# A change to a kernel

A Trainium2 kernel in raw Bass. Each change is traced through the code before it is run; then its result is given, and at the end why.

## The inputs

From the reference program:

~~~python
D_MODEL = 1024
BATCH = 1
SEQ = 512
DEPTH = 1
DEC_BATCH = 8
DEC_SEQ = 1
PAST_LEN = 2048
PAGE_SIZE = 128
HEAD_DIM = 64
GROUP_WIDTH = D_MODEL // 4
A_HEADS = GROUP_WIDTH // HEAD_DIM
NSA_HEADS = GROUP_WIDTH // HEAD_DIM
DSA_HEADS = GROUP_WIDTH // HEAD_DIM
CONV_CH = GROUP_WIDTH
RWKV_W_RANK = 32
RWKV_A_RANK = 32
RWKV_G_RANK = 64
RWKV_DECAY_SCALE = 0.606531
RWKV_GN_EPS = 64e-5
NSA_CMP_BLOCK = 32
NSA_CMP_HIDDEN = 128
NSA_SEL_BLOCK = 64
NSA_TOPN = 16
NSA_LOCAL_BLOCKS = 2
NSA_WINDOW = 512
DSA_TOPK = 256
IDX_HEADS = 4
IDX_DIM = 32
CONV_K = 3
N_EXPERTS = 32
TOP_K = 4
EXPERT_FF = D_MODEL
SWIGLU_LIMIT = 7.0
SWIGLU_ALPHA = 1.702
MOE_MAX_BLOCK = 256
Q_BLOCK = 128
DN_ALPHA = (2 * DEPTH) ** 0.25
DN_BETA = (8 * DEPTH) ** -0.25
NEG_INF = -1e30
FORCE_SCORE = 1e4
A_COLS = 3 * GROUP_WIDTH + RWKV_W_RANK + RWKV_A_RANK + RWKV_G_RANK
B_COLS = GROUP_WIDTH + 6 * HEAD_DIM + 3 * NSA_HEADS
D_COLS = 3 * CONV_CH
IN_COLS = A_COLS + B_COLS + C_COLS + D_COLS
~~~

The reference program's inputs, by name, type and shape:

~~~text
x_prompt: float32 [1, 512, 1024]
x_sample: float32 [8, 1, 1024]
state_rwkv: float32 [1, 8, 4, 64, 64]
state_rwkv_shift: float32 [1, 8, 896]
cache_nsa_cmp: float32 [1, 160, 128, 2, 64]
cache_nsa_slc: float32 [1, 160, 128, 2, 64]
state_nsa_win: float32 [1, 8, 512, 2, 64]
cache_dsa_kv: float32 [1, 160, 128, 2, 64]
cache_dsa_idx: float32 [1, 160, 128, 32]
state_conv: float32 [1, 8, 2, 256]
page_table: int32 [8, 16]
c_prompt: float32 [1, 1024]
c_sample: float32 [8, 1024]
w_ada: float32 [1, 1024, 6144]
b_ada: float32 [1, 6144]
w_in: float32 [1, 1024, 2864]
w_out: float32 [1, 1024, 1024]
ln1_g: float32 [1, 1024]
ln1_b: float32 [1, 1024]
ln2_g: float32 [1, 1024]
ln2_b: float32 [1, 1024]
rwkv_mu: float32 [1, 896]
rwkv_w0: float32 [1, 256]
rwkv_w2: float32 [1, 32, 256]
rwkv_a0: float32 [1, 256]
rwkv_a2: float32 [1, 32, 256]
rwkv_g2: float32 [1, 64, 256]
rwkv_kk: float32 [1, 4, 64]
rwkv_ka: float32 [1, 4, 64]
rwkv_rk: float32 [1, 4, 64]
rwkv_gn_g: float32 [1, 256]
rwkv_gn_b: float32 [1, 256]
nsa_pe: float32 [1, 32, 2, 64]
nsa_w1: float32 [1, 2, 2048, 128]
nsa_w2: float32 [1, 2, 128, 64]
conv_w: float32 [1, 3, 256]
moe_wr: float32 [1, 1024, 32]
moe_br: float32 [1, 32]
moe_wgu: float32 [1, 32, 1024, 2048]
moe_bgu: float32 [1, 32, 2048]
moe_wd: float32 [1, 32, 1024, 1024]
moe_bd: float32 [1, 32, 1024]
~~~

## The kernel

This version passes the check below. Parts that the changes do not touch are left out, as marked.

~~~python
from contextlib import ExitStack
import numpy as np
import concourse.bass as bass
from concourse import mybir
F32 = mybir.dt.float32
I32 = mybir.dt.int32
U32 = mybir.dt.uint32
ALU = mybir.AluOpType
ACT = mybir.ActivationFunctionType
AX = mybir.AxisListType
ds = bass.ds
D = 1024
KD = D // 128
SEQ, DEC = 512, 8
NTOK = SEQ + DEC
# ... lines 16 to 19 left out
E, TOPK, FF = 32, 4, 1024
# ... lines 21 to 39 left out
def build(nc, io):
    top = ExitStack()
    with top:
# ... lines 43 to 49 left out
        ps = top.enter_context(nc.psum_tensor("ps", [128, 8, 512], F32))
# ... lines 51 to 58 left out
        G["outbuf"] = nc.dram_tensor("outbuf", (MAX_CH * SLOTS, D), F32, kind="Internal").ap()
# ... lines 60 to 96 left out
        for name, shape, dt in (("slot_i", [128, NT + 1, TOPK], I32),
                                ("gateW", [128, NT + 1, TOPK], F32),
                                ("GT", [E, NTOK], F32),
                                ("tab", [1, 2, E + 1], I32),
                                ("rowtok", [128, MAX_CH + AHEAD], I32),
# ... lines 102 to 112 left out
    ps, ident, ones, xh, w_ring = G["ps"], G["ident"], G["ones"], G["xh"], G["w_ring"]
# ... lines 114 to 208 left out
    ps, ident, xh, w_ring, w_in = G["ps"], G["ident"], G["xh"], G["w_ring"], G["w_in"]
# ... lines 210 to 307 left out
    ps, ident, ones = G["ps"], G["ident"], G["ones"]
# ... lines 309 to 885 left out
def block_compress(nc, io, G, ctx, sem, sbt):
    ps, ident = G["ps"], G["ident"]
# ... lines 888 to 905 left out
    r_mm, r_ev, t_mm, h_mm, g_ok, o_mm = (sem(n) for n in ("r_mm", "r_ev", "ct_mm", "ch_mm", "cg_ok", "co_mm"))
    tv_ev, ta_ev, x_ev = sem("ct_ev_v"), sem("ct_ev_a"), sem("cx_ev")
    OUTS = (4, 5, 6, 7)
    with nc.Block() as block:
        @block.sync
        def _(sp):
# ... lines 912 to 918 left out
            for c in range(4):
                sp.wait_ge(r_ev, c + 1)
# ... lines 921 to 927 left out
            sp.wait_ge(r_ev, 5)
# ... lines 929 to 944 left out
        def _(v):
# ... lines 946 to 954 left out
            for c in range(4):
                v.wait_ge(r_mm, c + 1)
                v.tensor_copy(rowsV[:, c].rearrange("p t n -> p (t n)"), ps[:, c % 4, :]).then_inc(r_ev, 1)
# ... lines 958 to 965 left out
            v.sem_inc(r_ev, 1)
# ... lines 967 to 989 left out
        def _(act):
# ... lines 991 to 1005 left out
            act.wait_ge(r_ev, 5)
# ... lines 1007 to 1009 left out
        def _(pe):
# ... lines 1011 to 1023 left out
            pe.wait_ge(r_ev, 5)
# ... lines 1025 to 1066 left out
def block_prompt_attention(nc, io, G, ctx, sem, sbt):
    ps, ident = G["ps"], G["ident"]
# ... lines 1069 to 1107 left out
    with nc.Block() as block:
        @block.sync
        def _(sp):
            sp.wait_ge(zero_ok, 1)
            for r in range(NTOK * TOPK, MAX_CH * SLOTS, 128):
                n = min(128, MAX_CH * SLOTS - r)
                sp.dma_start(G["outbuf"][r:r + n], zero[0:n]).then_inc(zero_st, 16)
            sp.wait_ge(zero_st, 16 * -(-(MAX_CH * SLOTS - NTOK * TOPK) // 128))
# ... lines 1116 to 1335 left out
    ps, ident, ones, mixT = G["ps"], G["ident"], G["ones"], G["mixT"]
# ... lines 1337 to 1732 left out
SLOTS = 32
MAX_CH = (NTOK * TOPK + E * SLOTS) // SLOTS
# ... lines 1735 to 1739 left out
def block_out_router(nc, io, G, ctx, sem, sbt):
    ps, ident, ones, mixT = G["ps"], G["ident"], G["ones"], G["mixT"]
    vlink, alink, plink = G["vlink"], G["alink"], G["plink"]
    slot_i, gateW, GT, tab, rowtok, biasT = (G[n] for n in ("slot_i", "gateW", "GT", "tab", "rowtok", "biasT"))
# ... lines 1744 to 1783 left out
    HI = sbt(ctx, "HI", [128, TOPK, NR, MAX_CH])
# ... lines 1785 to 1789 left out
    with nc.Block() as block:
# ... lines 1791 to 1815 left out
        def _(pe):
# ... lines 1817 to 1865 left out
            for k in range(TOPK):
                for t in range(NR):
                    for c in range(BLK):
                        m = pe.matmul(ps[SLOTS * c:SLOTS * c + SLOTS, 4, 0:MAX_CH], LO[:, k, t], HI[:, k, t],
# ... lines 1870 to 1903 left out
        def _(v):
# ... lines 1905 to 1985 left out
            L(v.tensor_copy(tab[0:1, 0, 0:E + 1], firstc[0:1]))
            L(v.tensor_copy(tab[0:1, 1, 0:E], nch[0:1]))
            L(v.memset(tab[0:1, 1, E:E + 1], 1))
# ... lines 1989 to 2005 left out
            L(TT(kt(HI[:]), iot[:, 0:MAX_CH].unsqueeze(1).broadcast_to((128, TOPK * NR, MAX_CH)), pf(0, MAX_CH), ALU.is_equal))
            v.sem_inc(rv, 1)
            v.wait_ge(rp, 2)
            L(v.memset(rowtok[:, MAX_CH:MAX_CH + AHEAD], 0))
            L(v.tensor_scalar(rowtok[:, 0:MAX_CH], ps[:, 4, 0:MAX_CH], float(BLK), blkf[:, 0:1], ALU.mult, ALU.add))
NQ = 4
OFF = NQ - 1
def block_experts(nc, io, G, ctx, sem, sbt):
    ps, ident, tab, rowtok, biasT = (G[n] for n in ("ps", "ident", "tab", "rowtok", "biasT"))
# ... lines 2015 to 2023 left out
    orow = sbt(ctx, "orow", [128, 256])
# ... lines 2025 to 2030 left out
    v_own, d_mm, r_ev, r_st, act_go = (sem("m_" + n) for n in ("v_own", "d_mm", "r_ev", "r_st", "act_go"))
    rows4 = lambda r: r.rearrange("r (g c) -> g r c", g=BLK)
    with nc.Block() as block:
        @block.sync
        def _(sp):
            def weights(b, e, F=None):
# ... lines 2037 to 2044 left out
                for p in range(2):
                    if F is not None:
                        sp.wait_ge(d_mm, F * 2 + p)
# ... lines 2048 to 2051 left out
            with sp.Fori(0, E // 2 - 1) as i:
                for b in range(2):
                    weights(b, 2 * i + (2 + b), sp.value_load(tab[0:1, 0, ds(2 * i + (1 + b), 1)], min_val=1, max_val=MAX_CH))
        @block.gpsimd
        def _(pool):
            total = pool.value_load(tab[0:1, 0, E:E + 1], min_val=E, max_val=MAX_CH)
# ... lines 2058 to 2062 left out
            with pool.Fori(1, total + 1) as g:
# ... lines 2064 to 2069 left out
        def _(pe):
            def turn_tokens():
                for t in range(2):
                    m = pe.transpose(ps[:, 4, t * 128:(t + 1) * 128], xg[:, t * 128:(t + 1) * 128], ident[:])
                m.then_inc(x_t, 1)
            def gate_up(p, q, b, i, g):
                if p == 0:
                    pe.wait_ge(gu_in[b][q], 16 * i + 16)
                    pe.sem_inc(pe_go, 1)
                if q == 0:
                    pe.wait_ge(gu_ev, 2 * g + p + 1)
                    pe.sem_inc(pe_go, 1)
                for t in range(2):
                    for c in range(BLK):
                        f = (4 * p + c) * 128
                        m = pe.matmul(ps[32 * c:32 * c + 32, p, 0:256].rearrange("r (s n) -> r s n", s=2),
                                      xT[:, t, 32 * q:32 * q + 32], wgu[b][:, 2 * q + t, :, f:f + 128],
                                      start=(q == 0 and t == 0), stop=(q == NQ - 1 and t == 1))
                if q == NQ - 1:
                    m.then_inc(bank_mm, 1)
                elif p == 1:
                    m.then_inc(gu_mm, 1)
            def turn_hidden(p, g):
                pe.wait_ge(gu_ev, 2 * g + p + 3)
                pe.wait_ge(t_rd, 2 * g + p + 1)
                pe.sem_inc(pe_go, 1)
                for s in range(2):
                    m = pe.transpose(ps[:, 2 + p, s * 128:(s + 1) * 128], gs[:, p, s * 128:(s + 1) * 128], ident[:])
                m.then_inc(t_mm, 1)
            def down(p, b, i, g):
                pe.wait_ge(d_in[b][p], 16 * i + 16)
                pe.wait_ge(a_ok, 2 * g + p + 1)
                pe.sem_inc(pe_go, 1)
                for k in range(4 * p, 4 * p + 4):
                    for c in range(BLK):
                        m = pe.matmul(ps[32 * c:32 * c + 32, 6, 0:256], aT[:, k, :], wd[b][:, k, 256 * c:256 * c + 256],
                                      start=(k == 0), stop=(k == KD - 1))
                m.then_inc(d_mm, 1)
            def chunk(b, i, g):
                pe.wait_ge(x_ev, g + 1)
                for q in range(NQ):
                    gate_up(0, q, b, i, g)
                for q in range(NQ):
                    gate_up(1, q, b, i, g)
                    if q == 1:
                        turn_hidden(0, g)
                load_next(2 * i + b + 1)
                pe.wait_ge(x_in, 16 * g + 32)
                pe.sem_inc(pe_go, 1)
                turn_tokens()
                turn_hidden(1, g)
                pe.wait_ge(r_ev, g + 1)
                down(0, b, i, g)
                down(1, b, i, g)
            pe.sem_inc(gu_mm, OFF - 1)
            pe.sem_inc(d_mm, 1)
            pe.wait_ge(x_in, 16)
            turn_tokens()
            entry = [nc.alloc_registers(f"expert_{n}", engines=[pe.engine]) for n in ("first", "chunks")]
            def load_next(e):
                nc.regs_mov(entry[0], pe.value_load(tab[0:1, 0, ds(e, 1)], min_val=0, max_val=MAX_CH))
                nc.regs_mov(entry[1], pe.value_load(tab[0:1, 1, ds(e, 1)], min_val=1, max_val=MAX_N))
            nc.regs_mov(entry[0], 0)
            nc.regs_mov(entry[1], pe.value_load(tab[0:1, 1, 0:1], min_val=1, max_val=MAX_N))
            with pe.Fori(0, E // 2) as i:
                for b in range(2):
                    F0 = pe.snap(entry[0], min_val=0, max_val=MAX_CH - 1)
                    N = pe.snap(entry[1], min_val=1, max_val=MAX_N)
                    with pe.Fori(0, N) as j:
                        chunk(b, i, F0 + j)
        @block.scalar
        def _(act):
            def turned():
                nc.scalar.activation(xT[:].rearrange("p k t -> p (k t)"), ps[:, 4, 0:256], ACT.Copy).then_inc(x_ev, 1)
            def evacuate(p, g):
                act.wait_ge(bank_mm, 2 * g + p + 1)
                nc.scalar.activation(gs[:, p, :], ps[:, p, 0:256], ACT.Copy).then_inc(gu_ev, 1)
            def sigmoid(p, g):
                act.wait_ge(sg_in, 2 * g + p + 1)
                nc.scalar.activation(sg[:, p], hx[:, p, 0:4, :], ACT.Sigmoid, scale=1.702).then_inc(sg_ok, 1)
            def store(g):
# ... lines 2151 to 2157 stand in the diff
            turned()
            evacuate(0, 0)
            sigmoid(0, 0)
            evacuate(1, 0)
            act.wait_ge(x_t, 2)
            turned()
# ... lines 2164 to 2183 stand in the diff
                b = biasT[:, ds(e, 1), 8 * p:8 * p + 8].rearrange("p a c -> p (a c)").unsqueeze(2).broadcast_to((128, 8, SLOTS))
                v.wait_ge(t_mm, q + 1)
                TT(h, ps[:, 2 + p, 0:256].rearrange("p (a n) -> p a n", a=8), b, ALU.add).then_inc(t_rd, 1)
                v.wait_ge(t_rd, q + 3)
                TS(h, h, 7.0, None, ALU.min).then_inc(sg_in, 1)
                v.wait_ge(sg_in, q + 1)
                TS(h[:, 4:8, :], h[:, 4:8, :], -7.0, 1.0, ALU.max, ALU.add).then_inc(v_own, 1)
                v.wait_ge(v_own, 2 * q + 1)
                TT(h[:, 4:8, :], h[:, 4:8, :], h[:, 0:4, :], ALU.mult).then_inc(v_own, 1)
# ... lines 2193 to 2208 stand in the diff
    x1 = sbt(ctx, "x1", [128, NR, D])
    rowsg = sbt(ctx, "rowsg", [128, NR, TOPK, D])
    g2P = sbt(ctx, "g2P", [128, D])
    g2S = sbt(ctx, "g2S", [DEC, D])
    ln2 = sbt(ctx, "ln2", [128, 2, D])
    bd = sbt(ctx, "bd", [E, D])
    st = sbt(ctx, "st9", [128, 2, 6])
    mv = sbt(ctx, "mv9", [128, 2])
    rstd = sbt(ctx, "rstd9", [128, 1])
    x_in9, c_in9, b_in9, y_mm, y_rd, var9, rs9, out_ok, out_st = (sem("f_" + n) for n in (
        "x_in", "c_in", "b_in", "y_mm", "y_rd", "var", "rs", "out_ok", "out_st"))
    g_in = [sem(f"f_g_in{s}") for s in range(NR)]
    order = [NT] + list(range(NT))
    def rows_of(t):
        return 128 if t < NT else DEC
    with nc.Block() as block:
        @block.sync
        def _(sp):
            sp.dma_start(bd[:], io["moe_bd"][0]).then_inc(b_in9, 16)
            sp.dma_start(x1[0:DEC, NT, :], G["x2_dram"][SEQ:NTOK]).then_inc(x_in9, 16)
            sp.dma_start(x1[:, 0:NT, :], G["x2_dram"][0:SEQ].rearrange("(t p) d -> p t d", p=128)).then_inc(x_in9, 16)
            md = G["mod_dram"]
            sp.dma_start(g2P[:], bass.AP(md.tensor, 5 * D, [[0, 128], [1, D]])).then_inc(c_in9, 16)
            sp.dma_start(g2S[:], md[1:9, 5 * D:6 * D]).then_inc(c_in9, 16)
            for i, n in enumerate(("ln2_g", "ln2_b")):
                sp.dma_start(ln2[:, i], bass.AP(io[n].tensor, 0, [[0, 128], [1, D]])).then_inc(c_in9, 16)
            for s, t in enumerate(order):
                sp.wait_ge(out_ok, s + 1)
                if t < NT:
                    sp.dma_start(io["out0"][0, t * 128:(t + 1) * 128], x1[:, t]).then_inc(out_st, 16)
                else:
                    sp.dma_start(io["out1"].rearrange("b s d -> (b s) d"), x1[0:DEC, t]).then_inc(out_st, 16)
            sp.wait_ge(out_st, 16 * NR)
        @block.gpsimd
        def _(pool):
            for s, t in enumerate(order):
                r = rows_of(t)
                for k in range(TOPK):
                    nc.gpsimd.indirect_dma_start(rowsg[0:r, s, k], None, G["outbuf"],
                                                 bass.IndirectOffsetOnAxis(ap=slot_i[0:r, t, k:k + 1], axis=0))\
                        .then_inc(g_in[s], 16)
        @block.tensor
        def _(pe):
            pe.wait_ge(b_in9, 16)
            for s, t in enumerate(order):
                r = rows_of(t)
                if s >= 2:
                    pe.wait_ge(y_rd, s - 1)
                for a in range(2):
                    m = pe.matmul(ps[0:r, 2 * (s % 2) + a, :], GT[:, t * 128:t * 128 + r], bd[:, a * 512:(a + 1) * 512],
                                  start=True, stop=True)
                m.then_inc(y_mm, 1)
        @block.scalar
        def _(act):
            for s, t in enumerate(order):
                act.wait_ge(var9, s + 1)
                act.activation(rstd[0:rows_of(t)], mv[0:rows_of(t), 1:2], ACT.Sqrt).then_inc(rs9, 1)
        @block.vector
        def _(v):
            L = lambda i: vlink(v, i)
            v.wait_ge(x_in9, 32)
            v.wait_ge(c_in9, 64)
            for s, t in enumerate(order):
                r = rows_of(t)
                x = x1[0:r, t]
                y = rowsg[0:r, s, 0]
                half2 = lambda z: z.rearrange("p (a n) -> p a n", a=2)
                v.wait_ge(y_mm, s + 1)
                v.wait_ge(g_in[s], 16 * TOPK)
                L(v.scalar_tensor_tensor(half2(y), half2(y), gateW[0:r, t, 0:1], ps[0:r, 2 * (s % 2):2 * (s % 2) + 2, :],
                                         ALU.mult, ALU.add))
                v.sem_inc(y_rd, 1)
                for k in range(1, TOPK):
                    L(v.scalar_tensor_tensor(y, rowsg[0:r, s, k], gateW[0:r, t, k:k + 1], y, ALU.mult, ALU.add))
                L(v.tensor_tensor(y, y, (g2P if t < NT else g2S)[0:r], ALU.mult))
                L(v.scalar_tensor_tensor(x, x, DN_ALPHA, y, ALU.mult, ALU.add))
                for i in range(2):
                    L(v.bn_stats(st[0:r, i], x[:, i * 512:(i + 1) * 512]))
                L(v.bn_aggr(mv[0:r], st[0:r].rearrange("p a b -> p (a b)")))
                L(v.tensor_scalar(mv[0:r, 1:2], mv[0:r, 1:2], 1e-5, None, ALU.add))
# ... lines 2289 to 2318 left out
~~~

## The check

Each version is built for the chip and then run in the instruction-level simulator with its race detector on. The run must end, and the outputs must be finite and agree with the reference within bounds. A version can fail by a data race, a semaphore race, a deadlock, NaN or inf, wrong values, a read of memory that it has not written, or a refusal by the build. The simulator fills memory that was never written with NaN and refuses most reads of bytes that still belong to an earlier tile.

## Change 1, to the kernel above

~~~diff
--- before.py
+++ after.py
@@ -2151,7 +2151,7 @@
                 act.wait_ge(r_ev, g + 2)
                 act.dma_start(rows4(G["outbuf"][ds(g * SLOTS, SLOTS), :]), orow[:]).then_inc(r_st, 16)
             act.sem_inc(gu_ev, 2)
-            act.sem_inc(r_st, 16)
+            act.sem_inc(r_st, 32)
             nc.scalar.preload_act_table(ACT.Sigmoid)
             total = act.value_load(tab[0:1, 0, E:E + 1], min_val=E, max_val=MAX_CH)
             act.wait_ge(x_t, 1)
@@ -2164,20 +2164,19 @@
             sigmoid(1, 0)
             with act.Fori(1, total) as g:
                 evacuate(0, g)
+                sigmoid(0, g)
                 store(g - 1)
-                sigmoid(0, g)
                 evacuate(1, g)
                 act.wait_ge(x_t, g + 2)
                 turned()
                 sigmoid(1, g)
             store(total - 1)
-            act.wait_ge(r_st, 16 * total + 16)
+            act.wait_ge(r_st, 16 * total + 32)
             act.sem_inc(act_go, 1)
         @block.vector
         def _(v):
             TT, TS = v.tensor_tensor, v.tensor_scalar
             v.sem_inc(t_rd, 2)
-            v.sem_inc(r_ev, 1)
             def activate(p, e, g):
                 q = 2 * g + p
                 h = hx[:, p]
@@ -2193,16 +2192,19 @@
                 v.wait_ge(v_own, 2 * q + 2)
                 v.wait_ge(sg_ok, q + 1)
                 TT(aT[:, 4 * p:4 * p + 4, :], h[:, 4:8, :], sg[:, p], ALU.mult).then_inc(a_ok, 1)
+            def result(g):
+                v.wait_ge(d_mm, 2 * g + 1)
+                v.wait_ge(r_st, 16 * g + 16)
+                v.tensor_copy(orow[:], ps[:, 6, 0:256]).then_inc(r_ev, 1)
             with v.Fori(0, E) as e:
                 F0 = v.value_load(tab[0:1, 0, ds(e, 1)], min_val=0, max_val=MAX_CH - 1)
                 N = v.value_load(tab[0:1, 1, ds(e, 1)], min_val=1, max_val=MAX_N)
                 with v.Fori(0, N) as j:
                     g = F0 + j
                     activate(0, e, g)
+                    result(g)
                     activate(1, e, g)
-                    v.wait_ge(d_mm, 2 * g + 3)
-                    v.wait_ge(r_st, 16 * g + 16)
-                    v.tensor_copy(orow[:], ps[:, 6, 0:256]).then_inc(r_ev, 1)
+            result(v.value_load(tab[0:1, 0, E:E + 1], min_val=E, max_val=MAX_CH))
 def block_combine(nc, io, G, ctx, sem, sbt):
     ps, vlink = G["ps"], G["vlink"]
     slot_i, gateW, GT = G["slot_i"], G["gateW"], G["GT"]
~~~

### Trace

1. The diff, hunk by hunk.
- Scalar setup: the initial credit on `r_st` goes from 16 to 32.
- Scalar loop: `sigmoid(0, g)` now comes before `store(g - 1)`. This touches `hx`, `sg`, `sg_in`, `sg_ok`, `orow`, `r_ev` and `r_st`.
- Scalar tail: the last wait becomes `16 * total + 32`.
- Vector setup: the credit `v.sem_inc(r_ev, 1)` is removed.
- Vector: a new `result(g)` waits on `d_mm` 2g+1 and `r_st` 16g+16, then copies PSUM bank 6, columns 0:256, into `orow` and increments `r_ev`.
- Vector loop: the copy at the chunk's end goes. `result(g)` sits between the two `activate` calls, and one more call follows the loops with g = total.

2. Which chunk does `result(g)` copy? PE starts with `pe.sem_inc(d_mm, 1)`, and each `down` adds 1. After chunks 0..g-1, `d_mm` is 2g+1, so `result(g)` copies chunk g-1. `result(0)` passes on the setup credit alone and copies old content of bank 6. `result(1)` waits for 3, which is chunk 0 complete. The final call waits for 2·total+1, which is chunk total-1 complete. That makes total+1 copies, the first a dummy.

3. `r_ev` values. `result(0)` gives 1, `result(1)` gives 2, `result(g)` gives g+1. `store(g)` waits for g+2, so it follows `result(g+1)`, which holds chunk g: the right rows for `ds(g * SLOTS, SLOTS)`. `store(total - 1)` waits for total+1, which the call after the loop supplies. No store waits for 1, so the dummy content is never stored.

4. Is bank 6 overwritten before it is read? PE runs `pe.wait_ge(r_ev, g + 1)` before `down(0, b, i, g)`. At g=0 it needs the dummy copy done; at g=5 it needs 6, which is `result(5)`, the copy of chunk 4. With the setup credit gone, only copies raise `r_ev`. Both reuse of the bank and the dummy read against the first `down` are therefore ordered.

5. Is `orow` overwritten during a store? `r_st` starts at 32. `result(0)` needs 16 and `result(1)` needs 32, both credit only, and no store has been issued yet. `result(2)` needs 48: `store(0)` complete. In general 16g+16 is 32 + 16(g-1), so stores 0..g-2 are complete. `store(g-1)` needs `r_ev` g+1, which comes from `result(g)` itself, so only one store is in flight and no partial increments of a later DMA can fill the count. The Trainium skill on DMA warns of that mixing when two DMAs share a semaphore; here it cannot occur. The tail waits for 32 + 16·total, all stores.

6. The two `orow` writes by `result(0)` and `result(1)` have no store between them. Are they ordered? `result(1)` waits for `d_mm` 3, from `down(1)` of chunk 0, which follows PE's wait on `r_ev` 1. That closes it through semaphores.

7. The removed end-of-chunk wait, `d_mm` 2g+3, also held back the next chunk's writes to `aT`. Now `activate(0, g)` writes `aT[:, 0:4]` before `result(g)` waits. Can `down(0)` of g-1 still be reading? `activate(0, g)` starts with `v.wait_ge(t_mm, q + 1)`, 2g+1. That increment is on the last transpose of `turn_hidden(0, g)`, which PE issues after `down(1)` of g-1. The tensor engine page of the Trainium skill states that MATMULs start and complete in program order, and that a transpose is a MATMUL. Only LDWEIGHTS is pulled ahead, and `aT` is the stationary operand, but its load precedes the completion of its own matmul. So `t_mm` 2g+1 implies both downs of g-1 finished with `aT`.

8. `aT[:, 4:8]`, written by `activate(1, g)`, comes after `result(g)` has waited on `d_mm` 2g+1. Closed directly.

9. `hx` and `sg` after the removal. The last vector read of `hx[:, 0]` and `sg[:, 0]` for g-1 increments `a_ok`. PE's `down` waits for it, and `t_mm` 2g+1 follows. `sigmoid(0, g)` waits for `sg_in` 2g+1, raised after that. The scalar read of `hx` for g-1 was waited through `sg_ok`. Half 1 goes the same way through `t_mm` 2g+2. Closed.

10. Deadlock, trip g=1. Scalar: `evacuate(0,1)` needs `bank_mm` 3. PE reaches it once `down(1)` of chunk 0 has been issued, needing `a_ok` 2, from `activate(1,0)`, which needs `sigmoid(1,0)` in the prologue. PE then passes `turn_hidden(0,1)`: `gu_ev` 5 comes from `evacuate(0,1)` and `t_rd` 3 is already met. Vector runs `activate(0,1)`, needing `sg_ok` 3 from `sigmoid(0,1)`. That sigmoid now precedes `store(0)` on Scalar, so it runs. Vector then does `result(1)`, raising `r_ev` to 2; `store(0)` goes, then `evacuate(1,1)`, and `turn_hidden(1,1)` gets `gu_ev` 6. With the old order, `store(0)` would have blocked its own producer; the swap removes that cycle.

11. First trip: the prologue has `sigmoid(0, 0)` before `evacuate(1, 0)` and no store. `result(0)` needs `d_mm` 1 and `r_st` 16, both from setup increments. PE's wait for `r_ev` 1 comes after `turn_hidden(1,0)`, and Vector reaches `result(0)` after `activate(0,0)`, which does not need it. Last trip: PE finishes `down(1)` after `activate(1, total-1)`, Vector's final call needs `r_st` 16·total+16, that is `store(total-2)`, already issued in the loop. `store(total - 1)` follows. No cycle.

12. The weight reload waits, `sp.wait_ge(d_mm, F * 2 + p)`, see unchanged `d_mm` values. Waits in left-out lines cannot be checked.

13. The new `value_load` reads `tab[0:1, 0, E:E + 1]`, written in the router by the copy of `firstc` over 0:E+1, and loaded the same way by Scalar. Operands of the copy are fp32 PSUM into SBUF on Vector, legal. Is the dummy read of bank 6 a read of unwritten PSUM? Nothing in `block_experts` writes it first. `ps` is one tensor for the whole kernel, but the matmuls that fill bank 6 are left out, so coverage of all 128 partitions and 256 columns is not shown. If some part were unwritten, the dummy copy would be a read of memory that the kernel has not written, which the check can fail, even though `result(1)` overwrites `orow` before any store.

14. Weighing. Counts, reuse of bank 6, `orow`, `aT` and the order on Scalar all close. The riskiest new access is the `aT[:, 0:4]` write ahead of the `d_mm` wait, closed by `v.wait_ge(t_mm, q + 1)` with in-order MATMUL completion. The remaining uncertainty is the dummy read of bank 6, whose earlier writers are not printed. The forecast is a pass.

Verdict before the run: it passes the check (chance of passing: 82 in 100).

### Result

The version passed the check. It also gave the right result on a Trainium2 chip.

## Why change 1 passed

A near version deadlocked:

~~~text
DeadlockException: Deadlock detected!
simulate(): machine quiescent with 6 timeline(s) still parked — deadlock:
  Core 0: ACT waits for DVE, DVE waits for ACT.
  The program has branches, so an instruction said to be still to come may never run.
  Core 0: ACT is stuck at I-8770 (FusedRegOps, just before kernel.py:2152): m_r_ev (Sem237) is 1 and must be >= 2. DVE I-8371 (TensorCopy, kernel.py:2198) adds 1 on each pass of its loop, and DVE is stuck in that loop at I-8364; 1 more instruction would add to it.
[cut]
~~~

From that version to this one:

~~~diff
--- before.py
+++ after.py
@@ -2165,6 +2165,6 @@
             with act.Fori(1, total) as g:
                 evacuate(0, g)
+                sigmoid(0, g)
                 store(g - 1)
-                sigmoid(0, g)
                 evacuate(1, g)
                 act.wait_ge(x_t, g + 2)
~~~

The place most easily broken is the scalar loop. `result(g)` copies chunk g-1 and stands after `activate(0, e, g)`, whose last product waits on `v.wait_ge(sg_ok, q + 1)`. `store(g - 1)` waits for `r_ev` g+1, which only `result(g)` supplies. The line that keeps this right is `sigmoid(0, g)` placed before `store(g - 1)`: Scalar raises `sg_ok`, Vector finishes `activate(0, e, g)`, runs `result(g)`, and the store's wait is met.

The near version has the two calls the other way round. Its message shows ACT held with `m_r_ev` at 1 and 2 needed, which is `store(0)` at g=1. The value 1 is the dummy copy `result(0)`. DVE is in its loop at I-8364, likely the `sg_ok` wait of `activate(0, e, 1)` (the message does not name the semaphore), with the `TensorCopy` I-8371 still to come. Each engine waits for the other.

The rule comes from the code: Scalar's blocking wait must not precede the sigmoid that its own producer needs. The remaining counts also hold: `r_st` 16g+16 means g-1 finished stores after the credit of 32, and `down(0, b, i, g)` waits for `r_ev` g+1.

The trace in hindsight. The forecast was right. Step 10 decided it: it ran trip g=1 and stated that in the old order `store(0)` would block its own producer, which the near version's message bears out. Recounted: `gu_ev` 5 and 6, `t_rd` 3, `bank_mm` 3, `r_ev` 2, `d_mm` 3 and the last `r_st` wait of 32 + 16·total all agree with the code. Step 13 rested partly on left-out lines: the earlier writers of bank 6 are not printed. The simulator pass settles that the dummy copy broke no check there. Step 12 left unseen waits open, and the pass found no fault in them; the chip result, reported separately, was right.

To carry over. When a copy is moved one stage later between two engines in a software pipeline, run the second trip by hand and check that the consumer's blocking wait comes after every increment that the producer needs from that same engine.
